# A change to a kernel

A Trainium2 kernel in Tile. Each change is traced through the code before it is run; then its result is given, and at the end why.

## The inputs

From the reference program:

~~~python
D_MODEL = 1024
BATCH = 1
SEQ = 512
DEPTH = 2
CTX_LEN = 256
GRID_W = 64
RWKV_HEADS = 8
RWKV_HEAD_DIM = 64
RWKV_W = RWKV_HEADS * RWKV_HEAD_DIM
DECAY_LORA = 64
ICLR_LORA = 64
GATE_LORA = 128
RWKV_COLS = 3 * RWKV_W + DECAY_LORA + ICLR_LORA + GATE_LORA
N_DIR = 2
DIFF_HEADS = 8
DIFF_HEAD_DIM = 32
DIFF_V_DIM = 2 * DIFF_HEAD_DIM
DIFF_QK = DIFF_HEADS * 2 * DIFF_HEAD_DIM
DIFF_W = DIFF_HEADS * DIFF_V_DIM
DIFF_COLS = 2 * DIFF_QK + DIFF_W
IN_COLS = RWKV_COLS + DIFF_COLS
MIX_W = RWKV_W + DIFF_W
D_FF = 4 * D_MODEL
Q_BLOCK = 128
ROPE_BASE = 10000.0
NORM_EPS = 1e-6
LNX_EPS = 64e-5
SUBLN_EPS = 1e-5
kernel_name = "hybrid_rwkv7_diffattn_dit"
_drawn_inputs = setup_inputs
def setup_inputs(seed: int = 0) -> dict:
    key = jax.random.key(seed)
    ks = jax.random.split(key, 32)
    f32 = jnp.float32
    D = D_MODEL
    nrm = lambda k, shape, s: jax.random.normal(k, shape, f32) * s
    return {
        "x": nrm(ks[0], (BATCH, SEQ, D), 1.0),
        "c": nrm(ks[1], (BATCH, D), 1.0),
        "ctx": nrm(ks[2], (BATCH, CTX_LEN, D), 1.0),
        "c_ctx": nrm(ks[3], (D,), 1.0),
        "ada_w": nrm(ks[4], (DEPTH, D, 6 * D), 0.5 * D ** -0.5),
        "ada_b": nrm(ks[5], (DEPTH, 6 * D), 0.02),
        "g_pre_mix": 1.0 + nrm(ks[6], (DEPTH, D), 0.02),
        "g_post_mix": 1.0 + nrm(ks[7], (DEPTH, D), 0.02),
        "g_pre_mlp": 1.0 + nrm(ks[8], (DEPTH, D), 0.02),
        "g_post_mlp": 1.0 + nrm(ks[9], (DEPTH, D), 0.02),
        "w_in": nrm(ks[10], (DEPTH, D, IN_COLS), D ** -0.5),
        "shift_mu": jax.random.uniform(ks[11], (DEPTH, RWKV_COLS), f32),
        "k_k": 0.85 + nrm(ks[12], (DEPTH, RWKV_W), 0.02),
        "k_a": 1.0 + nrm(ks[13], (DEPTH, RWKV_W), 0.02),
        "w0": jax.random.uniform(ks[14], (DEPTH, N_DIR, RWKV_W), f32, -3.0, 0.0),
        "w_b": nrm(ks[15], (DEPTH, N_DIR, DECAY_LORA, RWKV_W), 0.1),
        "a0": nrm(ks[16], (DEPTH, N_DIR, RWKV_W), 0.1),
        "a_b": nrm(ks[17], (DEPTH, N_DIR, ICLR_LORA, RWKV_W), 0.1),
        "g_b": nrm(ks[18], (DEPTH, GATE_LORA, RWKV_W), GATE_LORA ** -0.5),
        "r_k": nrm(ks[19], (DEPTH, RWKV_HEADS, RWKV_HEAD_DIM), 0.1),
        "lnx_g": 1.0 + nrm(ks[20], (DEPTH, RWKV_W), 0.02),
        "lnx_b": nrm(ks[21], (DEPTH, RWKV_W), 0.02),
        "lam_q1": nrm(ks[22], (DEPTH, DIFF_HEAD_DIM), 0.1),
        "lam_k1": nrm(ks[23], (DEPTH, DIFF_HEAD_DIM), 0.1),
        "lam_q2": nrm(ks[24], (DEPTH, DIFF_HEAD_DIM), 0.1),
        "lam_k2": nrm(ks[25], (DEPTH, DIFF_HEAD_DIM), 0.1),
        "subln_g": 1.0 + nrm(ks[26], (DEPTH, DIFF_V_DIM), 0.02),
        "w_out": nrm(ks[27], (DEPTH, MIX_W, D), MIX_W ** -0.5),
        "w_ff1": nrm(ks[28], (DEPTH, D, D_FF), D ** -0.5),
        "w_ff2": nrm(ks[29], (DEPTH, D_FF, D), D_FF ** -0.5),
    }
def setup_inputs(seed=0):
    import zlib
    import numpy as np
    out = dict(_drawn_inputs(seed))
    spreads = {}
    factors = {'g_pre_mix': 5.218,
     'g_post_mix': 6.535,
     'g_pre_mlp': 6.364,
     'g_post_mlp': 6.776,
     'k_k': 64.0,
     'k_a': 37.324,
     'a0': 5.614,
     'lnx_g': 64.0,
     'lnx_b': 64.0,
     'lam_q1': 8.0,
     'lam_k1': 8.0,
     'lam_q2': 46.644,
     'lam_k2': 23.642,
     'subln_g': 61.444}
    for name, (base, spread) in spreads.items():
        noise = np.random.default_rng([zlib.crc32(name.encode()), seed]).standard_normal(out[name].shape)
        drawn = base * np.exp(spread * noise) if base else spread * noise
        out[name] = jnp.asarray(drawn.astype(out[name].dtype))
    for name, factor in factors.items():
        out[name] = (out[name] * factor).astype(out[name].dtype)
    return out
~~~

## The kernel

This version passes the check below. Parts that the changes do not touch are left out, as marked.

~~~python
import math
from contextlib import ExitStack
from itertools import islice
import numpy as np
import concourse.bass as bass
import concourse.tile as tile
from concourse import mybir
F32 = mybir.dt.float32
F32R = mybir.dt.float32r
AF = mybir.ActivationFunctionType
ALU = mybir.AluOpType
AX = mybir.AxisListType
PSUM = bass.MemoryType.PSUM
# ... lines 14 to 16 left out
T = 768
# ... lines 18 to 44 left out
def shape_consts():
# ... lines 46 to 59 left out
    half, w = cc // 16, cc % 16
# ... lines 61 to 135 left out
class K:
    def __init__(self, tc, I, out, dbg=None, stop=None):
        self.tc, self.nc, self.I, self.out = tc, tc.nc, I, out
# ... lines 139 to 141 left out
    def n(self, s):
        self.uid += 1
        return f"{s}_{self.uid}"
    def pool(self, es, name, bufs, space=None, side=None):
        kw = {} if space is None else {"space": space}
        if side is not None:
            kw["side"] = side
        return es.enter_context(self.tc.tile_pool(name=self.n(name), bufs=bufs, reuse_waits="tile", **kw))
    def run(self):
        with ExitStack() as es:
# ... lines 152 to 155 left out
            self.dr = es.enter_context(self.tc.tile_pool(name="dr", bufs=1, space=DRAM))
# ... lines 157 to 161 left out
    def setup(self):
        nc, I = self.nc, self.I
# ... lines 164 to 168 left out
        self.ident, self.bones, self.hsel, self.mf, self.mb = (C(k) for k, _ in CCOLS)
# ... lines 170 to 176 left out
        self.sc = self.cp.tile([128, 8, 32], F32, name="sc")
        nc.gpsimd.memset(self.sc, 0.0)
        nc.vector.tensor_tensor(self.sc[:, :, 0:2], cc, th, ALU.mult)
        self.pc, self.dc, self.nlam, self.mods = [], [], [], {}
# ... lines 181 to 217 left out
    def ada_half(self, l, ch, hf, ps, tag):
        nc = self.nc
        acc = ps.tile([128, 128], F32, name=self.n("adar"), tag=tag, bufs=1 if tag == "a" else 2)
        for kp in range(4):
            raw = self.raw(self.I["ada_w"][l, ch, hf, kp // 2][:, 2 * (kp % 2):2 * (kp % 2) + 2], [128, 2, 512])
            for k in range(2):
                for g in range(4):
                    nc.tensor.matmul(acc[32 * g:32 * g + 32, :], self.sc[:, 2 * kp + k, :],
                                     raw[:, k, g * 128:g * 128 + 128], start=(kp + k == 0), stop=(kp == 3 and k == 1),
                                     skip_group_check=True)
# ... lines 228 to 230 left out
    def ada_cols(self, l, kind, ps, tag="m"):
# ... lines 232 to 237 left out
        for hf in range(2):
            sl = slice(4 * hf, 4 * hf + 4)
            for s in range(2):
                yield from self.ada_half(l, 3 * j + s, hf, ps, tag)
                row = self.rp.tile([128, 128], F32, name=self.n("row"), tag="row")
                nc.scalar.copy(row, self.acc)
                yield
                pt = ps.tile([128, 128], F32, name=self.n("adat"), tag=tag, bufs=1 if tag == "a" else 2)
# ... lines 246 to 261 left out
        for hf in range(2):
# ... lines 263 to 265 left out
            row = self.rp.tile([128, 128], F32, name=self.n("row"), tag="row")
# ... lines 267 to 305 left out
        for _ in gen:
# ... lines 307 to 321 left out
    def norm_T(self, xn, group, mods, hT, pool, ps, toks):
# ... lines 323 to 327 left out
        for kt in range(8):
            pt = ps()
            for j in range(2):
                nc.tensor.transpose(pt[:, j], xn[j][:, kt * 128:kt * 128 + 128], self.ident)
            a, b = Am[:, kt, group:group + 1], Bm[:, kt, group:group + 1]
            h = cut(hh[kt])
            f = pool.tile([128, 2, 128], F32, name=self.n("hf"), tag="hf", bufs=3)
            if kt % 2:
                nc.scalar.activation(f, pt, AF.Identity, scale=a, bias=b)
                nc.gpsimd.tensor_copy(h, f)
            else:
                nc.scalar.activation(h, pt, AF.Identity, scale=a, bias=b)
                nc.vector.tensor_scalar(f, pt, a, b, ALU.mult, ALU.add)
            o = (nc.gpsimd if kt % 2 else nc.vector).tensor_tensor(cut(hl[kt]), f, h.bitcast(F32), ALU.subtract)
        self.normed = o.ins
    def layer(self, l):
        nc, I = self.nc, self.I
        last = l == L - 1
        if l == 0:
# ... lines 347 to 351 left out
            with ExitStack() as es:
# ... lines 353 to 355 left out
                ps = self.pool(es, "n0p", 2, PSUM)
                hh, hl = self.hT
                xT = np_.tile([128, 8, T], F32, name="xT", bufs=1)
                gen = self.ada_cols(0, "mix", ps)
                next(gen)
                for i in range(6):
                    x = xp.tile([128, 1024], F32, name=self.n("x"), tag="x")
                    nc.scalar.dma_start(x, self.xsrc[i])
                    junk = np_.tile([128, 1024], F32, name=self.n("junk"), tag="junk", bufs=3)
# ... lines 365 to 368 left out
                    for hf in range(2):
                        pt = ps.tile([128, 4, 128], F32, name=self.n("pt"), tag="pt")
                        for k in range(4):
                            kt = hf * 4 + k
                            nc.tensor.transpose(pt[:, k, :], junk[:, kt * 128:kt * 128 + 128], self.ident)
                        dst = xT[:, hf * 4:hf * 4 + 4, i * 128:i * 128 + 128]
                        if hf == 0:
                            nc.scalar.copy(dst, pt)
                        else:
                            nc.vector.tensor_copy(dst, pt)
                Am, Bm = self.mods[(0, "mix")]
                for q in gen:
                    if q is None:
                        continue
                    for kt in range(4 * q, 4 * q + 4):
                        f = np_.tile([128, T], F32, name=self.n("hf"), tag="hf", bufs=2)
                        for g, sl in ((1, slice(0, 256)), (0, slice(256, 768))):
# ... lines 386 to 409 left out
    def phase_wr(self, l, last):
        nc, tc, I = self.nc, self.tc, self.I
# ... lines 412 to 418 left out
        qd = [[dr.tile([128, T], F32, name=f"qd{l}_{j}_{s}") for s in range(2)] for j in range(8)]
        LAT, CTX, ALL = slice(256, 768), slice(0, 256), slice(0, 768)
        i0 = 2 if last else 0
        esl, esr, esp = ExitStack(), ExitStack(), ExitStack()
        wpw = [self.pool(esl, "wp", 1) for _ in range(2)]
        zp = self.pool(esl, "zp", 2)
        z1p = self.pool(esl, "z1p", 1)
        pm = self.pool(esl, "pm", 2, PSUM)
# ... lines 427 to 430 left out
        p1 = self.pool(esr, "p1", 2, PSUM, side="right")
        psc = self.pool(esr, "psc", 2, PSUM, side="right")
# ... lines 433 to 446 left out
        def unit(shape, products, evac):
# ... lines 448 to 455 left out
            pend.append(lambda: evac(ps))
        def big(pairs, n):
            step = 6 if n == 512 else 12
            def products(ps):
                yield from ((1.3 for _ in self.mm3(ps, pairs, step)))
# ... lines 461 to 475 left out
        def qk_post(j, raw, wc):
            def rot(ps):
                nc.tensor.matmul(ps, perm, raw[:, LAT], start=True, stop=True)
            def evac(ps):
# ... lines 480 to 492 left out
                pend.append(split)
            return lambda: unit([128, 512], small(rot, 0.9), evac)
        def qk_evac(j, sl, wc, box):
            def evac(ps):
                if not box:
                    box.append(zp.tile([128, T], F32, name=self.n("qraw"), tag="qraw"))
                nc.scalar.activation(box[0][:, sl], ps, AF.Copy, scale=32.0 ** -0.5 if j < 4 else 1.0)
                if sl is LAT:
                    posts.append((clock[0], qk_post(j, box[0], wc)))
            return evac
        def sums_post(q, sq, sl):
            def mm(ps):
                nc.tensor.matmul(ps, self.hsel[:, q * 8:q * 8 + 8], sq[:, sl], start=True, stop=True)
            def evac(ps):
                if q == 0 and sl is CTX:
                    sums.append(z1p.tile([8, T], F32, name=self.n("ssum"), tag="ssum"))
# ... lines 509 to 512 left out
                if q == 3 and sl is LAT:
                    posts.append((clock[0] + 1, rnorm_post))
            return lambda: unit([8, sl.stop - sl.start], small(mm, 0.9 if sl is LAT else 0.45), evac)
        sums = []
        def rnorm_post():
            def mm(ps):
                for i in range(6):
                    nc.tensor.transpose(ps[:, i, :], sums[0][:, i * 128:i * 128 + 128], self.ident[0:8, 0:8])
            def evac(ps):
                rn = self.sm.tile([128, 48], F32, name=self.n("rn"), tag="rn", bufs=1)
# ... lines 523 to 525 left out
                for q in range(4):
                    box = []
                    for g in range(2):
                        posts.append((clock[0] + 1 + q // 2, kk_post(q, g, r6, box)))
            yield from unit([128, 6, 8], small(mm, 0.3), evac)
        def kk_post(q, g, r6, box):
            n3 = 4 if g == 0 else 2
            sl = slice(g * 512, g * 512 + n3 * 128)
            def mm(ps):
# ... lines 535 to 540 left out
                for i in range(n3):
                    ti = g * 4 + i
                    nc.tensor.transpose(ps[:, i * 128:i * 128 + 128], box[0][:, ti * 128:ti * 128 + 128], self.ident)
# ... lines 544 to 549 left out
        def vt_post(q, g, zr, box):
            n3 = 4 if g == 0 else 2
            def mm(ps):
                if g == 0:
                    box.append(zp.tile([128, T], F32, name=self.n("vs"), tag="qraw"))
                for i in range(n3):
                    ti = g * 4 + i
                    nc.tensor.transpose(ps[:, i * 128:i * 128 + 128], zr[:, ti * 128:ti * 128 + 128], self.ident)
            def evac(ps):
                vs = box[0]
                nc.scalar.copy(vs[:, g * 512:g * 512 + n3 * 128], ps)
# ... lines 561 to 565 left out
        def gate_post(q, sl, zr, box, rg):
            def mm(ps):
                if sl is LAT:
                    box.append(zp.tile([128, T], F32, name=self.n("gs"), tag="qraw"))
                nc.tensor.matmul(ps, gb[:, q * 128:q * 128 + 128], zr[:, sl], start=True, stop=True)
            def evac(ps):
                nc.scalar.copy(box[0][:, sl], ps)
# ... lines 573 to 575 left out
        def rw_evac(j, sl, wc, box):
# ... lines 577 to 579 left out
            def evac(ps):
# ... lines 581 to 585 left out
                nc.scalar.copy(z[:, a:b], ps)
                nc.scalar.activation(zr[:, sl], ps, AF.Identity, scale=mu1)
                nc.gpsimd.tensor_tensor(s[:, sl], z[:, a - 1:b - 1], z[:, a + 1:b + 1], ALU.add)
                if sl is LAT:
                    pend.append(finish)
            def finish():
# ... lines 592 to 599 left out
                if 4 <= j < 8:
                    sq = zp.tile([128, T], F32, name=self.n("sq"), tag="zs")
                    nc.scalar.activation(sq, zr, AF.Square, scale=self.P(l, "kk")[:, j - 4:j - 3])
                    for x in (CTX, LAT):
                        posts.append((now, sums_post(j - 4, sq, x)))
                if 8 <= j < 12:
                    b2 = []
                    for g in range(2):
                        posts.append((now, vt_post(j - 8, g, zr, b2)))
                if j == 13:
                    nc.scalar.activation(zr[:, rg], zr[:, rg], AF.Tanh, scale=0.5)
                    nc.vector.tensor_scalar(zr[:, rg], zr[:, rg], 0.5, 0.5, ALU.mult, ALU.add)
                    for q in range(4):
                        b2 = []
                        for x in ((LAT,) if last else (LAT, CTX)):
                            posts.append((now, gate_post(q, x, zr, b2, rg)))
            return evac
        def stream(order):
            loads = (r for p in order for r in self.halves(I["w_in"][l, p], [128, 8, 256]))
            ring = [next(loads) for _ in range(3)]
            def feed():
                for _ in range(2):
# ... lines 622 to 624 left out
            for n, p in enumerate(order):
                wh, wl = w
                nxt = lambda: self.split_w(None, [128, 8, 256], feed(), wpw[(n + 1) % 2])
                if p >= 11:
# ... lines 629 to 636 left out
                    for i, b in turns:
                        tk = slice(i * 128, i * 128 + 128)
                        cs = slice((p - 11 + b) * 256, (p - 11 + b) * 256 + 256)
# ... lines 640 to 644 left out
                        yield from unit([128, 256], big([(hh[k][:, tk], hl[k][:, tk], wb[0][:, k, :], wb[1][:, k, :])
                                                         for k in range(8)], 256),
                                        lambda ps, i=i, cs=cs: nc.scalar.copy(vn[:, i, cs], ps))
# ... lines 648 to 650 left out
                else:
                    for c in range(2):
                        cs = slice(c * 128, c * 128 + 128)
# ... lines 654 to 675 left out
        def stacks(h):
            j, o = h // 2, (h % 2) * 64
            qs = st.tile([128, 2, T], F32R, name=self.n("qs"), tag="qs")
            ks = st.tile([128, 2, T], F32R, name=self.n("ks"), tag="ks")
            rg = LAT if last else ALL
            for b in range(4):
                nc.gpsimd.dma_start(qs[32 * b:32 * b + 32, :, rg],
                                    qd[j][b // 2][o:o + 64, rg].rearrange("(h p) t -> p h t", p=32))
                nc.gpsimd.dma_start(ks[32 * b:32 * b + 32, :, :],
                                    qd[4 + j][b % 2][o:o + 64, :].rearrange("(h p) t -> p h t", p=32))
            return qs, ks
        def stA(h, i, qs, ks):
            nk = 2 if i < 2 else 6
            tk = slice(i * 128, i * 128 + 128)
            e = []
            ls = self.sm.tile([128, 2], F32, name=self.n("ll"), tag="ll")
            for br in range(2):
                sc = psc.tile([128, nk * 128], F32, name=self.n("sc"), tag="sc")
                for k0 in range(0, nk * 128, 512):
                    k1 = min(k0 + 512, nk * 128)
                    nc.tensor.matmul(sc[:, k0:k1], qs[:, br, tk], ks[:, br, k0:k1], start=True, stop=True)
                nm = self.sm.tile([128, 1], F32, name=self.n("nm"), tag="nm")
                nc.vector.tensor_reduce(nm, sc, AX.X, ALU.max, negate=True)
                ee = ep.tile([128, nk * 128], F32, name=self.n("e"), tag=f"e{br}")
                nc.scalar.activation(ee, sc, AF.Exp, bias=nm, accum_out=ls[:, br:br + 1])
                e.append(ee)
            return h, i, nk, e, ls
        def stB(s):
# ... lines 704 to 710 left out
            for k0 in range(0, nk, 4):
                k1 = min(k0 + 4, nk)
                pt = p1.tile([128, (k1 - k0) * 128], F32, name=self.n("ptr"), tag="tr")
                for k in range(k0, k1):
                    nc.tensor.transpose(pt[:, (k - k0) * 128:(k - k0) * 128 + 128],
                                        e[0][:, k * 128:k * 128 + 128], self.ident)
                if k0 == 0:
                    nc.scalar.copy(pT[:, k0 * 128:k1 * 128], pt)
                else:
                    nc.vector.tensor_copy(pT[:, k0 * 128:k1 * 128], pt)
            return h, i, nk, pT, ri
        ots = {}
        def stC(s):
            h, i, nk, pT, ri = s
            if h // 2 not in ots:
                ots[h // 2] = ap.tile([128, 6, 128], F32, name=self.n("ot"), tag="ot", bufs=2)
# ... lines 727 to 732 left out
        def subln(j):
# ... lines 734 to 738 left out
            nc.vector.tensor_reduce(s8, sq.rearrange("p i (h c) -> p (i h) c", h=2), AX.X, ALU.add)
# ... lines 740 to 746 left out
            for k0 in range(0, nt, 4):
                k1 = min(k0 + 4, nt)
                pt = p1.tile([128, (k1 - k0) * 128], F32, name=self.n("otp"), tag="tr")
                for k in range(k0, k1):
                    nc.tensor.transpose(pt[:, (k - k0) * 128:(k - k0) * 128 + 128], o[:, k, :], self.ident)
                nc.scalar.activation(oT[:, k0 * 128:k1 * 128], pt, AF.Identity, scale=self.Q(l, "subs"))
# ... lines 753 to 761 left out
        per = FILLS[l]
        sk = {0: stacks(0)}
        sa, sb, sn = [], [], Fill()
        for n in range(len(items) + 2):
# ... lines 766 to 772 left out
            if n < len(items):
# ... lines 774 to 779 left out
                sa.append(stA(h, i, *sk[h]))
# ... lines 781 to 788 left out
            if sa and n > 0 and (n < len(items) and len(sa) > 1 or n >= len(items)):
                sb.append(stB(sa.pop(0)))
# ... lines 791 to 818 left out
    def recurrence(self, l, last, es, side):
        nc, tc, I, dr = self.nc, self.tc, self.I, self.dr
# ... lines 821 to 823 left out
        setp = [self.pool(es, "sets", 1) for _ in range(4)]
        one = self.pool(es, "one", 1)
        pms = [self.pool(es, "pmr", 1, PSUM) for _ in range(2)]
        def bank(shape):
            p = pms.pop(0)
            pms.append(p)
            return p.tile(shape, F32, name=self.n("pb"), tag="m")
        late = {}
        wab = pwp.tile([128, 2, 512], F32, name=self.n("wab"))
        nc.sync.dma_start(wab, I["wab"][l].rearrange("d p c -> p d c"))
        ltz = [tp.tile([128, 2, 128], F32, name=self.n("ltz")) for _ in range(2)]
        for z in ltz:
            nc.gpsimd.memset(z, 0.0)
# ... lines 837 to 845 stand in the diff
        def tau(n, d):
            return n if d == 0 else (1, 0, 5, 4, 3, 2)[n]
        def prep_a(n, d, pp):
            need_y = not (last and n < 2)
            tok = slice(tau(n, d) * 128, tau(n, d) * 128 + 128)
            lt = ltz[d]
            if pp == 0:
                for a in range(2):
                    ps = slice(64 * a, 64 * a + 64)
                    nc.sync.dma_start(lt[ps, a, :], self.zd[16, ps, tok])
            ld = tp.tile([128, 6, 128], F32, name=self.n("ld"), tag="ld", bufs=3)
            j0 = 0 if need_y else 2
            nc.sync.dma_start(ld[:, j0:6, :], self.zd[3 * pp + j0:3 * pp + 6, :, tok].rearrange("j p t -> p j t"))
            pw = bank([128, 2, 2, 128])
            for p in range(2):
                cs = slice((pp + p) * 128, (pp + p) * 128 + 128)
                nc.tensor.matmul(pw[:, p, :, :], wab[:, d, cs], lt, start=True, stop=True, skip_group_check=True)
            th = tp.tile([128, 2, 128], F32, name=self.n("th"), tag="th", bufs=2)
            ta = tp.tile([128, 2, 128], F32, name=self.n("ta"), tag="ta", bufs=2)
# ... lines 865 to 872 left out
        def prep_b(n, d, pp, ld, th, ta):
            need_y = not (last and n < 2)
            if pp == 0:
                i = (2 * n + d) % 6
                if i not in kept:
                    kept[i] = setp[i].tile([128, 4096], F32, name=self.n("S"), tag="S")
                S = kept[i]
                dcv = one.tile([128, 8], F32, name=self.n("dc"), tag=f"dc{d}", bufs=3)
                sets[(n, d)] = (S[:, 0:1024].rearrange("p (u t) -> p u t", u=8),
                                S[:, 1024:2048].rearrange("p (u t) -> p u t", u=8),
                                S[:, 2048:4096].rearrange("p (u h t) -> p u h t", u=8, h=2), dcv)
            KR, BN, G, dcv = sets[(n, d)]
            msk = self.mf if d == 0 else self.mb
            nn = 128 if need_y else 64
# ... lines 887 to 890 left out
            us = slice(2 * pp, 2 * pp + 4)
            r, k, kk = (ld[:, 2 * a:2 * a + 2, :] for a in range(3))
            sg = tp.tile([128, 4, 65], F32, name=self.n("sg"), tag="sg", bufs=2)
            nc.gpsimd.memset(sg[:, :, 0:1] if d == 0 else sg[:, :, 64:65], 0.0)
            nc.gpsimd.tensor_scalar(sg[:, :, off:off + 64], v4(th), 0.5, 0.5, ALU.mult, ALU.add)
            cs = tp.tile([128, 4, 65], F32, name=self.n("cs"), tag="cs", bufs=2)
# ... lines 897 to 901 left out
            ex = tp.tile([128, 4, 65], F32, name=self.n("ex"), tag="ex", bufs=2)
            nc.scalar.activation(ex, cs, AF.Exp, scale=-EM)
            xi = tp.tile([128, 4, 65], F32, name=self.n("xi"), tag="sg", bufs=2)[:, :, 0:64]
# ... lines 905 to 912 left out
            BK = tp.tile([128, 4, 128], F32, name=self.n("BK"), tag="BK", bufs=2)
            nc.vector.tensor_tensor(rv(BK[:, :, 0:64]), b3(v4(ta)), b3(xi), ALU.mult)
            nc.vector.tensor_tensor(BK[:, :, 64:128], v4(m1), xi, ALU.mult)
            nc.gpsimd.tensor_tensor(rv(KR[:, us, 0:64]), b3(v4(kk)), b3(ex[:, :, 1 - off:65 - off]), ALU.mult)
            if need_y:
                nc.gpsimd.tensor_tensor(KR[:, us, 64:128], v4(r), ex[:, :, off:off + 64], ALU.mult)
            nc.gpsimd.tensor_copy(dcv[:, us], ex[:, :, 64 if d == 0 else 0])
            yield
            for hf in range(2):
                hs = slice(hf * 64, hf * 64 + 64)
                pgt = bank([128, 4, 128])
                for u in range(4):
                    nc.tensor.matmul(pgt[:, u, 0:nn], BK[hs, u, :], KR[hs, 2 * pp + u, 0:nn],
                                     start=True, stop=True, skip_group_check=True)
                nc.vector.tensor_tensor(G[:, us, hf, 0:nn], pgt[:, :, 0:nn],
                                        msk[:, 0:nn].unsqueeze(1).to_broadcast([128, 4, nn]), ALU.mult)
            yield
            pt = bank([128, 512])
            for u in range(4):
                nc.tensor.transpose(pt[:, u * 128:u * 128 + 128], BK[:, u, :], self.ident)
            nc.scalar.copy(BN[:, us, :].rearrange("p u t -> p (u t)"), pt)
# ... lines 934 to 936 left out
        def preps():
            todo = [(n, d, pp) for n in range(6) for d in range(2) for pp in (0, 2)]
            nxt = prep_a(*todo[0])
            for i, it in enumerate(todo):
# ... lines 941 to 945 left out
                if it[1:] == (1, 2):
                    ready.append(it[0])
# ... lines 948 to 953 left out
        def relay(n, d):
            if n not in das:
                das[n] = dr.tile([64, 1024], F32, name=self.n("da"))
            G = sets[(n, d)][2]
            for bl in range(2):
                bs = slice(32 * bl, 32 * bl + 32)
                nc.sync.dma_start(das[n][base(d, bl), :].rearrange("u (s t) -> s u t", s=32),
                                  G[bs, :, :, bs].rearrange("s u h t -> s (u h) t"))
        def base(d, bl):
            b = (bl + d) % 2 * 32 + d * 16
            return slice(b, b + 16)
# ... lines 965 to 977 left out
        def inv(n):
            N = iv.tile([128, 32, 32], F32, name=self.n("N"), tag="N", bufs=2)
            W = iv.tile([128, 16, 32], F32, name=self.n("W"), tag="W", bufs=2)
            da = das[n].rearrange("u (i r t) -> u i r t", r=2, t=32)
            for par in range(2):
                ps = slice(64 * par, 64 * par + 64)
# ... lines 984 to 993 left out
            nc.scalar.copy(R, W.rearrange("p s t -> p t s"))
# ... lines 995 to 1002 left out
            for d in range(2):
                for bl in range(2):
                    bs = slice(32 * bl, 32 * bl + 32)
# ... lines 1006 to 1011 left out
        def merge(n):
            TT = tts.pop(n)
            Gs = [sets[(n, d)][2].rearrange("s u h t -> s (u h) t") for d in range(2)]
            a, e = slice(0, 32), slice(32, 64)
# ... lines 1016 to 1018 left out
            for u in range(16):
                nc.tensor.matmul(zps[e, u, :], Gs[0][a, u, 32:64], TT[a, u, :],
                                 start=True, stop=True, skip_group_check=True)
                nc.tensor.matmul(zps[a, u, :], Gs[1][e, u, 0:32], TT[e, u, :],
                                 start=True, stop=True, skip_group_check=True)
            nc.scalar.copy(Z.rearrange("p u (i r) -> p u r i", r=2), zps.rearrange("p u (r i) -> p u r i", r=2))
            nps = get([64, 16, 32])
            for u in range(16):
                nc.tensor.matmul(nps[a, u, :], Z[e, u, :], Gs[0][e, u, 32:64],
                                 start=True, stop=True, skip_group_check=True)
                nc.tensor.matmul(nps[e, u, :], Z[a, u, :], Gs[1][a, u, 0:32],
                                 start=True, stop=True, skip_group_check=True)
            nc.vector.tensor_copy(Gs[0][a, :, 32:64], nps[a])
            nc.scalar.copy(Gs[1][e, :, 0:32], nps[e])
# ... lines 1033 to 1039 stand in the diff
                t0 = tau(n, d) * 128 + q * 64
# ... lines 1041 to 1068 stand in the diff
            if not final:
# ... lines 1070 to 1108 stand in the diff
        def finish(ti):
            Yt = ytiles[ti][0]
            tok = slice(ti * 128, ti * 128 + 128)
            if "Y" in self.dbg and l == self.dbg.get("layer", 0):
                nc.sync.dma_start(self.dbg["Y"][tok, :], Yt)
            if ti < 2:
                rk = fp.tile([128, 2, 4, 128], F32, name=self.n("frk"), tag="frk")
                v = fp.tile([128, 4, 128], F32, name=self.n("fv"), tag="fv")
                sq = fp.tile([128, 512], F32, name=self.n("ysq"), tag="ysq")
            else:
                if not spare:
                    S = kept[3].rearrange("p (a c) -> p a c", a=2)
                    spare.extend([S[:, 0], S[:, 1]])
# ... lines 1122 to 1129 left out
            y3 = Yt.rearrange("p (h c) -> p h c", h=8)
            s8 = self.sm.tile([128, 8], F32, name=self.n("y8"), tag="y8")
            nc.vector.tensor_reduce(s8, y3, AX.X, ALU.add)
# ... lines 1133 to 1135 left out
            nc.scalar.activation(sq, Yt, AF.Square)
            v8 = self.sm.tile([128, 8], F32, name=self.n("v8"), tag="v8")
            nc.vector.tensor_reduce(v8, sq.rearrange("p (h c) -> p h c", h=8), AX.X, ALU.add)
            rs = self.rstd(v8, 64.0, 64e-5, 8)
            nc.vector.tensor_tensor(y3, y3, rs.unsqueeze(2).to_broadcast([128, 8, 64]), ALU.mult)
            yield
            nc.gpsimd.tensor_tensor(r, r, k, ALU.mult)
            nc.gpsimd.tensor_tensor(r, r, self.P(l, "rk").rearrange("p (q c) -> p q c", q=2).unsqueeze(3).to_broadcast([128, 2, 2, 128]), ALU.mult)
            pb = bank([128, 4, 128])
            nc.tensor.matmul(pb.rearrange("p j t -> p (j t)"), self.bones, r, start=True, stop=True)
            nc.vector.tensor_tensor(v, pb, v, ALU.mult)
            gt = rk[:, 0]
            nc.sync.dma_start(gt, self.gd[:, :, tok].rearrange("j p t -> p j t"))
# ... lines 1149 to 1155 stand in the diff
                                     bias=self.P(l, "lnb")[:, p:p + 1])
            nc.gpsimd.tensor_tensor(o1, o1, v, ALU.add)
            nc.vector.tensor_tensor(o1, o1, gt, ALU.mult)
            nc.sync.dma_start(self.od[0:4, :, tok].rearrange("j p t -> p j t"), o1)
            yield
        def prologue():
            while 1 not in ready:
                yield next(prepg)
# ... lines 1164 to 1180 stand in the diff
            for kd, how in kinds:
                ada.add((self.ada_rows if how == "rows" else self.ada_cols)(l, kd, pa, "a"))
            if l == 0:
                ada.add(self.ada_cols(1, "mix", pa, "a"))
            work = Fill()
            prep_until(1)
            for n in range(6):
                if n == 0:
                    merge(0)
                    merge(1)
                elif n < 5:
                    self.now(inv(n + 1))
                for j in range(2):
                    nst = 0
                    for _ in step(n, j):
# ... lines 1196 to 1200 left out
                        for _ in range(4):
                            if n < 4 and n + 2 not in ready:
                                next(prepg)
                if n < 4:
                    prep_until(n + 2)
                while done:
                    work.add(finish(done.pop(0)))
            work.drain()
            ada.drain()
            if l == self.dbg.get("layer", 0) and "orT" in self.dbg:
# ... lines 1211 to 1217 stand in the diff
        nc = self.nc
        junk = junk()
        ss = self.sm.tile([128, 1], F32, name=self.n("ss"), tag="ss")
        nc.scalar.activation(junk, ob, AF.Square, accum_out=ss)
        r = self.rstd(ss, 1024.0, 1e-6, 1)
        nc.vector.scalar_tensor_tensor(ob, ob, r, Gb, ALU.mult, ALU.mult)
        nc.vector.tensor_tensor(x, x, ob, ALU.add)
    def load_gb(self, l, kind, pool):
        Gb = pool.tile([128, 2, 1024], F32, name=self.n("Gb"))
        gd = self.mods[(l, kind, "row")]
# ... lines 1228 to 1230 left out
    def phase_o(self, l, last):
        nc, tc, I, dr = self.nc, self.tc, self.I, self.dr
        pairs = ([] if last else [(0, 1)]) + [(3, 4), (2, 5)]
        tiles = [i for p in pairs for i in p]
        self.fes = ExitStack()
        self.wus = [self.pool(self.fes, "wu", 1, side="right") for _ in range(2)]
        self.hT = hh, hl = self.new_hT()
        with ExitStack() as es:
            olp = self.pool(es, "ol", 3)
            W = [self.w_tiles([128, 8, 256], self.pool(es, "wp", 1)) for _ in range(4)]
            op = self.pool(es, "op", 1)
            t2 = self.pool(es, "ot2", 1)
            ppt = self.pool(es, "ppt", 2, PSUM)
            pm = [self.pool(es, "pmo", 1, PSUM) for _ in range(4)]
            units = 0
            pt = lambda: ppt.tile([128, 2, 128], F32, name=self.n("pt"), tag="pt")
            junk = lambda: t2.tile([128, 1024], F32, name=self.n("junk"), tag="junk")
            def part(kg, i):
                o = olp.tile([128, 4, 128], F32, name=self.n("ol"), tag="ol")
                tk = slice(i * 128, i * 128 + 128)
# ... lines 1251 to 1265 left out
            self.xm = [dr.tile([128, 1024], F32, name=f"xm{l}_{i}") for i in range(6)]
            order = [4, 5, 6, 7, 0, 1, 2, 3]
            for pair in pairs:
                xs = []
                for i in pair:
                    tk = slice(i * 128, i * 128 + 128)
                    ob = op.tile([128, 1024], F32, name=self.n("ob"), tag="ob", bufs=4)
                    for pc in range(4):
# ... lines 1274 to 1278 left out
                        nc.scalar.copy(ob[:, pc * 256:pc * 256 + 256], pv)
                    x = t2.tile([128, 1024], F32, name=self.n("x"), tag="x", bufs=4)
# ... lines 1281 to 1285 left out
                    xs.append(ob)
                self.norm_T(xs, 1 if pair[0] < 2 else 0, self.mods[(l, "mlp")], self.hT, t2, pt,
# ... lines 1288 to 1291 left out
    def phase_f(self, l, last):
        nc, tc, I, dr = self.nc, self.tc, self.I, self.dr
# ... lines 1294 to 1300 left out
        H = [slice((i0 + nt * a) * 128, (i0 + nt * a) * 128 + W) for a in range(2)]
        HS = [slice(0, W), slice(W, 2 * W)]
        add, sub = ALU.add, ALU.subtract
        with ExitStack() as es:
            sp = self.pool(es, "fs", 1)
            sq = [sp.tile([128, 2 * W], F32, name=self.n("fs")) for _ in range(4)]
            ssp = self.pool(es, "fss", 2)
            fap = [self.pool(es, "fa", 1) for _ in range(4 if last else 2)]
            wus = self.wus + [self.pool(es, "wu", 1) for _ in range(4 if last else 1)]
# ... lines 1310 to 1312 left out
            acc = [None] * i0 + [op.tile([128, 1024], F32, name=self.n("acc")) for _ in range(i0, 6)]
            U2 = [op.tile([128, 512], F32, name=self.n("fu")) for _ in range(nt)]
            pm2 = self.pool(es, "pmg", 4, PSUM)
            pm = self.pool(es, "pmf", 4, PSUM)
# ... lines 1317 to 1326 left out
            def unit(src, m, pool=None):
                if pool is None:
                    pool = wus.pop(0)
                    wus.append(pool)
# ... lines 1331 to 1366 left out
            def weights():
                while len(ready) < ahead:
                    ready.append(next(coming, None))
# ... lines 1370 to 1376 left out
            def ff1_plain(extra):
                ws = []
                def piece(pc):
                    while len(ws) <= pc:
                        ws.append([])
                        for k in range(2):
                            n = 2 * len(ws) - 2 + k
                            ws[-1].append(unit(load(n % 3, lines(k, len(ws) - 1, 0)), 4, extra if n == 3 else None))
                    return ws[pc]
                for i, j in groups:
                    for c in range(4):
                        w = piece(c // 2)
                        cs = slice(c % 2 * 128, c % 2 * 128 + 128)
# ... lines 1390 to 1396 left out
            def ff1(b):
                for c in range(4):
                    if c % 2 == 0:
                        w = [weights(), weights()]
                    cs = slice(c % 2 * 128, c % 2 * 128 + 128)
                    for t0, t1 in ((i0 * 128, i0 * 128 + 512),) + (() if last else ((512, T),)):
                        p = bank(t1 - t0)
                        self.now(self.mm3(p, [(w[k // 4][0][:, k % 4, cs], w[k // 4][1][:, k % 4, cs],
                                               hh[k][:, t0:t1], hl[k][:, t0:t1]) for k in range(8)]))
                        square(sq[c][:, t0 - i0 * 128:t1 - i0 * 128], p)
            xs = [dr.tile([128, 1024], F32, name=f"xs{l}_{i}") for i in range(6)]
            def split_s(x, pool=None):
                if pool is None:
                    pool = fap.pop(0)
                    fap.append(pool)
# ... lines 1412 to 1420 left out
            def ff2(b):
# ... lines 1422 to 1426 left out
                def times(a, w, old=None, pool=pm2):
                    res = []
                    for i in range(nt):
                        tk = slice(i * 128, i * 128 + 128)
                        p = old[i] if old else bank(512, pool)
                        self.now(self.mm3(p, [(a[0][:, k, tk], a[1][:, k, tk], w[0][:, k, :], w[1][:, k, :])
                                              for k in range(2)], start=old is None))
                        res.append(p)
                    return res
                def gather(dst, ps, fresh=False):
                    for d, p in zip(dst, ps):
                        if b == 0 and fresh:
                            nc.scalar.copy(d, p)
                        else:
                            nc.vector.tensor_tensor(d, p, d, add)
                t0, t1 = acc[i0:i0 + nt], acc[i0 + nt:]
                C11, Z, Q, V = ([t[:, o:o + 512] for t in ts] for ts in (t0, t1) for o in (0, 512))
# ... lines 1444 to 1446 left out
                X = times(a11, weights())
                gather(U2, X, True)
                times(a12, weights(), X)
                gather(C11, X, True)
# ... lines 1451 to 1454 left out
                Y = times(s3, weights())
                gather(V, Y, True)
                times(a22, weights(), Y)
                gather(Q, Y, True)
# ... lines 1459 to 1461 left out
                Y = times(s1, weights())
                gather(V, Y)
                times(split_s(S4), weights(), Y)
                gather(Z, Y, True)
# ... lines 1466 to 1469 left out
            def end(pe, pools):
# ... lines 1471 to 1474 left out
                wide = lambda tag, bufs: pe.tile([128, 1024], F32, name=self.n(tag), tag=tag, bufs=bufs)
                Gb = []
                for a in range(2):
                    Gb.append(wide("gb", 2))
# ... lines 1479 to 1487 left out
                for i in range(i0, 6):
                    a, tk = (i - i0) // nt, slice((i - i0) % nt * 128, (i - i0) % nt * 128 + 128)
# ... lines 1490 to 1500 left out
                    else:
                        nc.sync.dma_start(xs[i], x)
# ... lines 1503 to 1520 left out
            self.xsrc = xs
# ... lines 1522 to 1527 left out
    I = {k: nc.dram_tensor("in_" + k, v.shape, mybir.dt.from_np(v.dtype), kind="ExternalInput").ap()
         for k, v in A.items()}
# ... lines 1530 to 1534 left out
~~~

## The check

Each version is built for the chip and then run in the instruction-level simulator with its race detector on. The run must end, and the outputs must be finite and agree with the reference within bounds. A version can fail by a data race, a semaphore race, a deadlock, NaN or inf, wrong values, a read of memory that it has not written, or a refusal by the build. The simulator fills memory that was never written with NaN and refuses most reads of bytes that still belong to an earlier tile. Tile gives a tile its slot at its first write; tiles of one tag take their slots in the order in which the code first writes them, while other ready work may be reordered; a deadlock over slots is found when the kernel is built.

## Change 1, to the kernel above

~~~diff
--- before.py
+++ after.py
@@ -837,9 +837,8 @@
         scm = tp.tile([128, 260], F32, name=self.n("scm"))
         nc.gpsimd.memset(scm, 1.0)
         nc.gpsimd.memset(scm[:, 0:260:65], 0.0)
-        sbd = one.tile([128, 2, 4, 128], F32, name=self.n("sbd"))
-        nc.gpsimd.memset(sbd, 0.0)
-        sc = [one.tile([128, 4, 64], F32, name=self.n("sc")) for _ in range(2)]
+        state = lambda d: one.tile([128, 4, 64], F32, name=self.n("sc"), tag=f"sc{d}", bufs=2)
+        sc = [state(d) for d in range(2)]
         for s in sc:
             nc.gpsimd.memset(s, 0.0)
         ytiles, sets, kept, das = {}, {}, {}, {}
@@ -1033,7 +1032,6 @@
         def step(n, j):
             need_y = not (last and n < 2)
             final = n == 5 and j == 1
-            mw = 128 if need_y else 64
             S = []
             for d in range(2):
                 q = j if d == 0 else 1 - j
@@ -1041,28 +1039,32 @@
                 uv = uvp.tile([128, 8, 64], F32, name=self.n("uv"), tag=f"uv{d}", bufs=2)
                 ld = nc.sync.dma_start(uv[64:128], self.vnd[t0:t0 + 64, :].rearrange("t (h c) -> t h c", h=8))
                 self.gate = ld
+                nc.gpsimd.memset(uv[0:64], 0.0)
                 KR, BN, G, dcv = sets[(n, d)]
-                S.append(dict(q=q, t0=t0, uv=uv, KR=KR, BN=BN, G=G, dc=dcv))
+                S.append(dict(q=q, t0=t0, uv=uv, KR=KR, BN=BN, G=G, dc=dcv, old=sc[d]))
+            half = lambda h: slice((h % 2) * 64, (h % 2) * 64 + 64)
+            def from_state(out, s, c0):
+                for h in range(8):
+                    hs = half(h)
+                    nc.tensor.matmul(out[hs, h // 2, :], s["KR"][hs, h - h % 2 + s["q"], c0:c0 + 64], s["old"][hs, h // 2, :],
+                                     start=False, stop=False, skip_group_check=True)
             for d in range(2):
                 s = S[d]
-                q = s["q"]
-                X = s["X"] = px[d].tile([128, 512], F32, name=self.n("X"), tag=f"X{d}")
+                X = s["X"] = px[d].tile([128, 2, 4, 64], F32, name=self.n("X"), tag=f"X{d}")
                 for h in range(8):
-                    w = mw if h == 0 else 64
-                    nc.tensor.matmul(X[0:w, h * 64:h * 64 + 64], s["G"][64:128, h - h % 2 + q, h % 2, 0:w],
-                                     s["uv"][64:128, h, :], start=(h == 0), stop=False, skip_group_check=True)
-                for p in range(4):
-                    nc.tensor.matmul(X[0:mw, p * 128:p * 128 + 128], s["KR"][:, 2 * p + q, 0:mw], sbd[:, d, p, :],
-                                     start=False, stop=False, skip_group_check=True)
+                    nc.tensor.matmul(X[half(h), 0, h // 2, :], s["G"][:, h - h % 2 + s["q"], h % 2, 0:64],
+                                     s["uv"][:, h, :], start=(h < 2), stop=False, skip_group_check=True)
+                from_state(X[:, 0], s, 0)
                 xs = s["xs"] = xsd[d]
-                nc.scalar.mul(xs[0:64], X[0:64, :], -1.0)
+                for hf in range(2):
+                    nc.scalar.mul(xs[0:64, hf], X[hf * 64:hf * 64 + 64, 0], -1.0)
                 yield
             for d in range(2):
                 s = S[d]
-                up = us[:, d]
+                up = s["X"][:, 1]
                 for h in range(8):
-                    nc.tensor.matmul(up[(h % 2) * 64:(h % 2) * 64 + 64, h // 2, :], s["G"][:, h - h % 2 + s["q"], h % 2, 0:64],
-                                     s["xs"][:, h * 64:h * 64 + 64], start=True, stop=True, skip_group_check=True)
+                    nc.tensor.matmul(up[half(h), h // 2, :], s["G"][:, h - h % 2 + s["q"], h % 2, 0:64],
+                                     s["xs"][:, h % 2, h // 2, :], start=True, stop=True, skip_group_check=True)
                 for hf in range(2):
                     nc.scalar.copy(s["uv"][0:64, hf:8:2, :], up[hf * 64:hf * 64 + 64])
                 yield
@@ -1070,39 +1072,35 @@
                 for d in range(2):
                     s = S[d]
                     q = s["q"]
-                    sp = us[:, d]
+                    sp = s["X"][:, 1]
                     for h in range(8):
-                        hs = slice((h % 2) * 64, (h % 2) * 64 + 64)
-                        nc.tensor.matmul(sp[hs, h // 2, :], s["BN"][:, h - h % 2 + q, hs], s["uv"][:, h, :],
+                        nc.tensor.matmul(sp[half(h), h // 2, :], s["BN"][:, h - h % 2 + q, half(h)], s["uv"][:, h, :],
                                          start=True, stop=True, skip_group_check=True)
                     tt = uvp.tile([128, 4, 64], F32, name=self.n("st"), tag="st")
-                    nc.vector.tensor_tensor(tt, sp, sc[d], ALU.add)
+                    nc.vector.tensor_tensor(tt, sp, s["old"], ALU.add)
                     dcv = s["dc"][:, q:8:2].unsqueeze(2).to_broadcast([128, 4, 64])
+                    sc[d] = state(d)
                     nc.vector.tensor_tensor(sc[d], tt, dcv, ALU.mult)
-                    for hf in range(2):
-                        hs = slice(hf * 64, hf * 64 + 64)
-                        nc.scalar.copy(sbd[hs, d, :, hs], sc[d][hs])
                     yield
             if need_y:
                 for d in range(2):
                     s = S[d]
-                    X = s["X"]
+                    Y = yp.tile([128, 4, 64], F32, name=self.n("Yb"), tag="Yb")
                     for h in range(8):
-                        ks = slice(0, 64 if h == 0 else 128)
-                        nc.tensor.matmul(X[64:128, h * 64:h * 64 + 64],
-                                         s["G"][ks, h - h % 2 + s["q"], h % 2, 64:128],
-                                         s["uv"][ks, h, :], start=False, stop=(h == 7), skip_group_check=True)
+                        nc.tensor.matmul(Y[half(h), h // 2, :], s["G"][:, h - h % 2 + s["q"], h % 2, 64:128],
+                                         s["uv"][:, h, :], start=(h < 2), stop=False, skip_group_check=True)
+                    from_state(Y, s, 64)
                     ti, hp = s["t0"] // 128, (s["t0"] // 64) % 2
                     if ti not in ytiles:
                         ytiles[ti] = [fp.tile([128, 512], F32, name=self.n("Y"), tag="Y", bufs=4), {}]
                     Yt, seen = ytiles[ti]
-                    yo = Yt[hp * 64:hp * 64 + 64, :]
+                    yo = Yt[:, hp * 256:hp * 256 + 256].rearrange("p (j c) -> p j c", j=4)
                     if hp not in seen:
                         seen[hp] = 1
-                        nc.scalar.copy(yo, X[64:128, :])
+                        nc.scalar.copy(yo, Y)
                     else:
                         seen[hp] = 2
-                        nc.vector.tensor_tensor(yo, X[64:128, :], yo, ALU.add)
+                        nc.vector.tensor_tensor(yo, Y, yo, ALU.add)
                     if len(seen) == 2 and min(seen.values()) == 2:
                         done.append(ti)
                     yield
@@ -1149,7 +1147,12 @@
             yield
             pt = bank([128, 4, 128])
             for p in range(4):
-                nc.tensor.transpose(pt[:, p, :], Yt[:, p * 128:p * 128 + 128], self.ident)
+                for hp in range(2):
+                    for hf in range(2):
+                        hs = slice(hf * 64, hf * 64 + 64)
+                        c0 = hp * 256 + p * 64
+                        nc.tensor.matmul(pt[hs, p, hp * 64:hp * 64 + 64], Yt[hs, c0:c0 + 64], self.ident[hs, hs],
+                                         start=True, stop=True, skip_group_check=True)
             o1 = sq.rearrange("p (j t) -> p j t", j=4)
             for p in range(4):
                 nc.scalar.activation(o1[:, p, :], pt[:, p, :], AF.Identity, scale=self.P(l, "lng")[:, p:p + 1],
@@ -1164,17 +1167,17 @@
             yield from inv(0)
             yield from inv(1)
         def rest():
-            nonlocal uvp, fp, px, us, xsd
+            nonlocal uvp, fp, px, yp, xsd
             side.drain()
             setp.extend([self.pool(es, "sets", 1) for _ in range(2)])
             uvp = self.pool(es, "uvp", 2)
-            xsd = [uvp.tile([128, 512], F32, name=self.n("xs"), bufs=1) for _ in range(2)]
+            xsd = [uvp.tile([128, 2, 4, 64], F32, name=self.n("xs"), bufs=1) for _ in range(2)]
             for x in xsd:
                 nc.gpsimd.memset(x[64:128], 0.0)
             fp = self.pool(es, "fp", 1)
             pg, pa, *px = (self.pool(es, "pg", 1, PSUM) for _ in range(4))
             late["pg"] = lambda shape: pg.tile(shape, F32, name=self.n("pg"), tag="g")
-            us = self.pool(es, "pus", 1, PSUM).tile([128, 2, 4, 64], F32, name=self.n("us"))
+            yp = self.pool(es, "pyb", 1, PSUM)
             pms.append(self.pool(es, "pmr", 1, PSUM))
             ada = Fill()
             kinds = (("mix", "rows"), ("mlp", "cols"), ("mlp", "rows"))
@@ -1211,7 +1214,7 @@
                 for j in range(4):
                     nc.sync.dma_start(self.dbg["orT"][j], self.od[j])
         done, spare = [], []
-        uvp = fp = px = us = xsd = None
+        uvp = fp = px = yp = xsd = None
         side.add(prologue())
         return rest
     def post_norm(self, ob, Gb, x, junk):
~~~

### Trace

1. Diff by hunk.
 - Setup: `sbd` goes; `sc` becomes `state(d)`, tag `sc{d}`, `bufs=2`, in pool `one`.
 - `step` head: `mw` goes; `uv[0:64]` gets a memset; `old=sc[d]` is stored; `half` and `from_state` are new. X becomes [128,2,4,64], `xs` is indexed by head parity, and `up` and `sp` move from `us` into `X[:, 1]`.
 - State update: reads `s["old"]` and writes a fresh tile.
 - Y: a separate PSUM tile `Yb`; `Yt` changes layout to partition (hf,t), column (hp,j,c).
 - `finish`: four 64x64 matmuls per p replace one transpose.
 - `rest`: `us` becomes pool `yp`; `xsd` gets a new shape.
 - Last hunk: the initial None list.

2. Space. X is 2·4·64·4 = 2048 bytes, exactly one bank. `Yb` is 1024 bytes, padded to one bank. The banks are two early `pmr`, then `pg`, `pa`, two in `px`, `pyb` and the third `pmr`: 8, with `pyb` in place of `pus`. In SBUF, `sbd` frees 4096 bytes per partition and `sc` grows from 2·1024 to 4·1024, so usage shrinks. `xs` stays at 2048 bytes.

3. Is the state update algebraically the same? The old matmul used `KR[:, 2*p+q]` against a block-diagonal `sbd` holding `sc[d][hs]` at columns hs. The new one uses `KR[hs, h - h % 2 + q, c0:c0+64]` against `old[hs, h // 2]`. For h=0, index q, rows 0:64; for h=5, index 4+q, rows 64:128, pair 2; for h=7, index 6+q, pair 3. These are the same products without the zero blocks. c0=0 picks kk and c0=64 picks r, which `prep_b` writes under `need_y`; the Y branch is under the same condition.

4. Does X read unwritten or wrong rows? It was `G[64:128]` with `uv[64:128]`; now it is all 128 rows. `nc.gpsimd.memset(uv[0:64], 0.0)` supplies the upper half, and `G[:, us, hf, 0:nn]` was written on 128 partitions with nn at least 64, then partly replaced by the inverse. Rows 0:64 of columns 0:64 are also what the `up` matmul multiplies, so they must be finite there; times zero they add nothing. The DMA fills `uv[64:128]`, disjoint from the memset. The later `scalar.copy` into `uv[0:64]` overwrites bytes that X reads first; Tile orders that from the access history.

5. Accumulation bits in X. h=0 with start writes partitions 0:64, clearing quadrants 0 and 1 of the bank; h=1 with start clears quadrants 2 and 3. h=2..7 find clear bits at their columns and overwrite, setting them. `from_state` then finds h=0..7 set and adds. The Trainium skill's PSUM page says the clear covers bank times written quadrants, so h=1 does not disturb h=0. An X tile left from an earlier step is harmless: start clears the whole 2 KiB, half 1 included.

6. Does writing `X[:, 1]` spoil half 0? Each `up` matmul has start=True and clears bits in the same bank, but only bits, not data, and nothing accumulates into half 0 later. `up[h]` for h=2 clears the bit of h=0's columns; that value is already final. `xs` is read from half 0 before `up`, since `up` takes `xs` as its operand. `sp` overwrites half 1 after `scalar.copy` took it into `uv`; `sp` reads that `uv`. The engine changes on this bank, PE to ACT to PE to ACT to PE to DVE, all lie in one tile, where Tile serializes same-bank pairs of two engines.

7. Row tiles. `from_state` alternates rows 0:64 and 64:128 into one bank. Could neighbours run together and collide? Even h writes quadrants 0,1 from row tile 0; odd h writes quadrants 2,3 from row tile 64. The measured collision on the PSUM page is on one bank and quadrant. AWS's wording there is wider, different row tiles of one bank, so this is the riskiest form. `merge` in the passing code interleaves `zps[e]` from rows a and `zps[a]` from rows e within one bank, the same diagonal separation. That shows the check accepts the pattern; the quadrant separation closes the collision itself. The K=128 matmuls of G share row groups with either tile and precede in queue order.

8. `xs` and `up`. `xs[0:64, hf]` takes `X[hf*64:hf*64+64, 0]`, shapes [64,4,64] both; rows are t. `up` reads `xs[:, h % 2, h // 2, :]`, which is -X of head h. `memset(x[64:128], 0.0)` covers the lower rows for both parities. `uv[0:64, hf:8:2]` receives heads of parity hf: consistent.

9. State rotation. Step 0: old=S0 (memset), writes S1. Step 1: old=S1, writes S2 into S0's slot. S0's last readers are step 0's `from_state(Y, ...)` and `tt`, both earlier in program order, so the slot comes free with no cycle. A middle step k has the same form. In the final step no new tile is made and Y reads the live old. When `need_y` is false the readers are fewer. `old=sc[d]` is captured when a step begins; `for _ in step(n, j)` runs the previous one to its end. Y needs the state before the update, and receives it although S1 was written first.

10. Y. Fresh bank; h<2 start; all 128 rows of G columns 64:128 with `uv` complete (rows 0:64 from `up`). The old form split h=0 because its v part was already in X; now all heads are uniform, and none is counted twice. `stop=False` throughout: the PSUM page says last_mm has no effect, and X was read mid-group already. With one buffer, d=1's Y waits for d=0's evacuation, issued earlier. The DVE add has one PSUM input.

11. `Yt` and `finish`. `yo` for hp covers 256 columns, all partitions; hp=0 and 1 fill 512, so `len(seen) == 2` means everything is written. The statistics group 64 consecutive columns: group hp*4+j on partition hf*64+t is one head and token, so normalization still runs over c. Lines 1133 to 1135 are not printed; the visible multiply broadcasts per group of `y3`.

12. Transposition. `pt[hs, p, hp*64:...]` = `Yt[hs, c0:c0+64]`.T times identity: partition hf*64+c, token hp*64+t, pair p. That is the old channel order, matching `lng[:, p]`. `self.ident[hs, hs]` is a true 64x64 identity. All 128·512 elements of `pt` are written: 16 matmuls of 64x64. Each start clears bits only.

13. Names. `us` in `prep_b` is a local slice; `mw` and `sbd` have no remaining printed use; `yp` is nonlocal in `rest` and set before `step` runs. `spare` reuses `kept[3]`, whose last reads in step n=4 precede the finish added after it.

14. Weighing. No fault is established. The riskiest new access is `from_state` accumulating from two row tiles into one bank; `out[hs, h // 2, :]` with the same hs as its rows keeps them on separate quadrants, and `start=(h < 2)` leaves the right bits. The forecast is a pass, with residual doubt over unprinted lines.

Verdict before the run: it passes the check (chance of passing: 88 in 100).

### Result

The version passed the check. It also gave the right result on a Trainium2 chip.

## Why change 1 passed

A near version failed with a data race:

~~~text
PsumBankConflict: PSUM bank conflict (core 0): PE WRITE(X_1214_5297) and the earlier PE WRITE(X_1214_5297) both use PSUM bank 4, partitions 0-31, and nothing orders them: the earlier instruction is PE instruction #2420 and engine PE is only synchronized with PE instructions through #2378. PSUM collision: two Tensor Engine matmuls from different row tiles (stationary operands at SBUF partitions 64 and 0, tiling mode 64x64) write the same PSUM bank quadrant (partitions 0-63 and 0-63) without ordering. The PE array runs different row tiles of one tiling mode concurrently; on trn2 this is NRT error 1004 (PSUM_COLLISION) at 4 or more fp32 columns per matmul and silently wrong sums at 1-2 columns. [cut]
~~~

From that version to this one:

~~~diff
--- before.py
+++ after.py
@@ -1040,10 +1040,10 @@
                 ld = nc.sync.dma_start(uv[64:128], self.vnd[t0:t0 + 64, :].rearrange("t (h c) -> t h c", h=8))
                 self.gate = ld
+                nc.gpsimd.memset(uv[0:64], 0.0)
                 KR, BN, G, dcv = sets[(n, d)]
                 S.append(dict(q=q, t0=t0, uv=uv, KR=KR, BN=BN, G=G, dc=dcv, old=sc[d]))
             half = lambda h: slice((h % 2) * 64, (h % 2) * 64 + 64)
-            odd_first = [h + 1 - 2 * (h % 2) for h in range(8)]
             def from_state(out, s, c0):
-                for h in odd_first:
+                for h in range(8):
                     hs = half(h)
                     nc.tensor.matmul(out[hs, h // 2, :], s["KR"][hs, h - h % 2 + s["q"], c0:c0 + 64], s["old"][hs, h // 2, :],
@@ -1052,7 +1052,7 @@
                 s = S[d]
                 X = s["X"] = px[d].tile([128, 2, 4, 64], F32, name=self.n("X"), tag=f"X{d}")
-                for h in odd_first:
-                    nc.tensor.matmul(X[half(h), 0, h // 2, :], s["G"][64:128, h - h % 2 + s["q"], h % 2, 0:64],
-                                     s["uv"][64:128, h, :], start=(h < 2), stop=False, skip_group_check=True)
+                for h in range(8):
+                    nc.tensor.matmul(X[half(h), 0, h // 2, :], s["G"][:, h - h % 2 + s["q"], h % 2, 0:64],
+                                     s["uv"][:, h, :], start=(h < 2), stop=False, skip_group_check=True)
                 from_state(X[:, 0], s, 0)
                 xs = s["xs"] = xsd[d]
~~~

The weak spot is the handover inside one bank of `X`, from the G·uv products to `from_state`. The rule comes from the message and the PSUM page: two matmuls from different row tiles of one tiling mode must not write one bank quadrant without ordering.

In the near version every head took `s["G"][64:128, ...]`, so even heads wrote `X[0:64]` from partition 64. `from_state` then wrote even heads to the same partitions from `KR[0:64]`. That matches the message: partitions 64 and 0, mode 64x64, both writing 0-63. The pair is likely a late even G product such as h=6 and `from_state` h=0; the message gives no head. `odd_first` reordered heads but left that pair unordered.

Here `s["G"][:, ...]` has 128 contraction rows, so it is no 64-row tile beside `KR`. `memset(uv[0:64], 0.0)` makes the added rows contribute zero. Within `from_state`, even heads go from rows 0:64 to partitions 0:64 and odd heads from 64:128 to 64:128, which are different quadrants. AWS's wording forbids different row tiles in one bank; the page's measured case is bank and quadrant, and checker and chip accepted this form.

The original kernel also had `G[64:128]` before a state product, but that product used `s["KR"][:, ...]`, all 128 rows.

The trace in hindsight. The forecast was right. Step 7 decided it: it paired the row tiles with quadrants and noted that the G products have K=128 and share row groups with either tile. It gave that half a sentence; step 4 treated the widening to 128 rows only as a data question, so the reason for the memset was not stated as the row-tile hazard. The result settles the doubt over AWS's wider wording for this diagonal form in these runs, and the unprinted normalization lines of step 11. Steps 4 and 11 leaned on left-out lines for the inverse and the mean; step 7 used `merge`, whose `get` is not printed, as evidence that the check accepts the pattern.

To carry over. When a matmul in an accumulation group is narrowed to 64 contraction rows, list for each bank quadrant the start partition of every stationary operand that writes it. Two different 64-row tiles of one tiling mode on one quadrant need ordering, and reordering the heads did not supply it here.
